# A change to a kernel

A Trainium2 kernel in raw Bass. Each change is traced through the code before it is run; then its result is given, and at the end why.

## The inputs

From the reference program:

~~~python
D_MODEL = 1024
BATCH = 1
SEQ = 512
DEPTH = 1
GRID_W = 64
CTX_LEN = 256
N_HEADS = 16
Q_RANK = 256
KV_RANK = 128
NOPE_DIM = 64
ROPE_DIM = 32
V_DIM = 64
ROPE_THETA = 10000.0
Q_BLOCK = 128
ATTN_SCALE = (NOPE_DIM + ROPE_DIM) ** -0.5
CONV_CH = D_MODEL
CONV_WIDTH = 31
CONV_HALF = CONV_WIDTH // 2
P_HEADS = 8
N_KEYS = 128
N_EXPERTS = N_KEYS * N_KEYS
P_DK = 256
P_TOPK = 16
P_CHUNK = 128
EPS = 1e-6
OFF_Q = 0
OFF_KV = Q_RANK
OFF_CONV = Q_RANK + KV_RANK + ROPE_DIM
OFF_GATE = OFF_CONV + 2 * CONV_CH
N_IN = OFF_GATE + 2 * D_MODEL
DEPTH_2 = 2
N_MIXERS = 2
N_A = (DEPTH_2 + 1) // 2
N_B = DEPTH_2 // 2
A_HEADS = 16
A_QK_DIM = 64
A_V_DIM = 64
A_KV_RANK = 256
IDX_HEADS = 8
IDX_DIM = 64
TOPK_MAX = 256
A_SPLITS = [A_HEADS * A_QK_DIM,
            A_HEADS * A_QK_DIM + A_KV_RANK,
            A_HEADS * A_QK_DIM + A_KV_RANK + IDX_HEADS * IDX_DIM,
            A_HEADS * A_QK_DIM + A_KV_RANK + IDX_HEADS * IDX_DIM + IDX_DIM]
A_IN = A_SPLITS[-1] + IDX_HEADS
def setup_inputs(seed=0):
    out = dict(first_inputs(seed))
    for name, value in second_inputs(seed + 1).items():
        if name != "x":
            out[name + "_2"] = value
    return out
def setup_inputs(seed=0):
    import zlib
    import numpy as np
    out = dict(_drawn_inputs(seed))
    spreads = {}
    factors = {'ctx': 3.555,
     'norm1_g': 5.769,
     'q_norm_g': 8.0,
     'kv_norm_g': 8.0,
     'conv_b': 6.969,
     'conv_ln_g': 5.741,
     'conv_ln_b': 8.0,
     'ada_b_2': 3.517,
     'a_kv_norm_2': 8.0,
     'b_subln_2': 8.0}
    for name, (base, spread) in spreads.items():
        noise = np.random.default_rng([zlib.crc32(name.encode()), seed]).standard_normal(out[name].shape)
        drawn = base * np.exp(spread * noise) if base else spread * noise
        out[name] = __import__('jax').numpy.asarray(drawn.astype(out[name].dtype))
    for name, factor in factors.items():
        out[name] = (out[name] * factor).astype(out[name].dtype)
    return out
~~~

## The kernel

This version passes the check below. Parts that the changes do not touch are left out, as marked.

~~~python
from contextlib import ExitStack
import numpy as np
import concourse.bass as bass
from concourse import mybir
F32 = mybir.dt.float32
F32R = mybir.dt.float32r
U32 = mybir.dt.uint32
ACT = mybir.ActivationFunctionType
ALU = mybir.AluOpType
AX = mybir.AxisListType
P = 128
D = 1024
KC = D // P
T = 512
TC = 256
TB = T // P
KEYS = T + TC
HEADS = 16
PAIRS = HEADS // 2
NOPE, ROPE, VD = 64, 32, 64
QK = NOPE + ROPE
# ... lines 22 to 29 stand in the diff
EPS1, EPS2 = 1e-6, 1e-5
NEG = -1e30
# ... lines 32 to 40 left out
RING = 4
# ... lines 42 to 45 left out
R_MLA = R_GATE + 4
R_WO = R_MLA + 2
R_PW = R_WO + 2
R_OUT = R_PW + 2
# ... lines 50 to 52 left out
R_UV = R_G + 9
R_DSA_IN = R_UV + 44
# ... lines 55 to 57 left out
R_DIFF = R_MLP1 + 16
# ... lines 59 to 61 left out
CHUNK_ROUNDS = NK // RING
# ... lines 63 to 65 left out
MODX_N = 32 + 96
# ... lines 67 to 76 left out
BIAS_Z = 640
# ... lines 78 to 82 left out
def build(nc, w_all, w_mods, w_modr, c_rows, x_t, ctx_t, pack, trig, sub_keys, rel_bias, bias_hot, b_lambda, out):
    gates_dram = nc.dram_tensor("gates_scratch", [16, P, T], F32).ap()
    peer_gate_dram = nc.dram_tensor("peer_gate_scratch", [16, P, P * 32], F32).ap()
    act_dram = nc.dram_tensor("act_scratch", [EARLY, P, RING, T], F32).ap()
    bias_row_dram = nc.dram_tensor("bias_row_scratch", [HEADS, P, BIAS_Z], F32)
    bias_rows = bias_row_dram.ap()
    with ExitStack() as ctx:
        def sem(name):
            return ctx.enter_context(nc.semaphore(name))
# ... lines 92 to 99 left out
        X = at(56, "X", [P, KC, T])
        RH = at(72, "RH", [P, KC, T], F32R)
        RL = at(88, "RL", [P, KC, T], F32R)
        sq = [at(104 + 2 * j, f"sq{j}", [P, T]) for j in range(2)]
        root = at(108, "root", [P, T])
        rinv = at(110, "rinv", [P, T])
        t_sb = [at(112 + 2 * j, f"t_sb{j}", [P, T]) for j in range(2)]
        f_sb = [at(116 + 2 * j, f"f_sb{j}", [P, T]) for j in range(2)]
        pk = at(120, "pk", [P, PACK])
        ident = at(122.5, "ident", [P, P])
        ones = at(123, "ones", [P, P])
        MOD = at(123.5, "MOD", [P, MOD_UP, 2])
        MODX = at(123.625, "MODX", [P, MODX_N])
        MOD2 = MODX[:, 32:MODX_N]
        gain = at(124.25, "gain", [P, 8, 2])
# ... lines 115 to 123 left out
        ypad = at(S, "ypad", [P, KC, T + 2 * HALF_W])
# ... lines 125 to 127 left out
        CKH = at(S + 31, "CKH", [P, KEYS], F32R)
# ... lines 129 to 141 left out
        Mg = at(S + 17, "Mg", [P, KC, T])
        gate_sb = at(S + 33, "gate_sb", [P, KC, T])
        VH = at(S + 49, "VH", [P, KC, T], F32R)
        VL = at(S + 65, "VL", [P, KC, T], F32R)
# ... lines 146 to 171 left out
        WH = [at(S + 32 + 8 * j, f"WH{j}", [P, RING, T], F32R) for j in range(2)]
        WL = [at(S + 48 + 8 * j, f"WL{j}", [P, RING, T], F32R) for j in range(2)]
        ge = [at(S + 64 + 2 * j, f"ge{j}", [P, T]) for j in range(RING)]
        wf = [at(S + 72 + 2 * j, f"wf{j}", [P, T]) for j in range(2)]
        KVH = at(S, "KVH", [P, 2, T], F32R)
# ... lines 177 to 201 left out
        Y2 = at(S + 64, "Y2", [P, KC, T])
        ps = ctx.enter_context(nc.psum_tensor("ps", [P, 8, T], F32))
        psf = ps[:].rearrange("p b t -> p (b t)")
        def bank(b, n=T):
            return psf[:, b * T:b * T + n]
        def col(name, k=0, n=1):
            c = _cols[name] + k
            return pk[:, c:c + n]
# ... lines 210 to 212 left out
        hi_done, lo_done, unit_done = sem("hi_done"), sem("lo_done"), sem("unit_done")
# ... lines 214 to 218 left out
        met = {n: sem(f"met_{n}") for n in ("pe", "act", "dve")}
        sq_done, sq_used, sums_done, root_done, rinv_done = (
            sem("sq_done"), sem("sq_used"), sem("sums_done"), sem("root_done"), sem("rinv_done"))
        norm_t, norm_f, norm_lo = sem("norm_t"), sem("norm_f"), sem("norm_lo")
        centred = sem("centred")
        x_made = sem("x_made")
# ... lines 225 to 230 left out
        s_done, max_done, exp_done, p_done, tp_done, tp_evac, pv_done, o_hi, o_lo = (
            sem("s_done"), sem("max_done"), sem("exp_done"), sem("p_done"), sem("tp_done"),
# ... lines 233 to 238 stand in the diff
        e_tp, hot_done, g_mm, g_evac = sem("e_tp"), sem("hot_done"), sem("g_mm"), sem("g_evac")
        g_out = [sem(f"g_out{j}") for j in range(2)]
        gl_in = [sem(f"gl_in{j}") for j in range(2)]
# ... lines 242 to 244 left out
        w_done, wh_done, wl_done, acc_mm, acc_done = (
            sem("w_done"), sem("wh_done"), sem("wl_done"), sem("acc_mm"), sem("acc_done"))
# ... lines 247 to 254 left out
        out_done = sem("out_done")
# ... lines 256 to 265 left out
        def meet(e, who, tally):
            tally["meet"] += 1
            e.drain().then_inc(met[who], 1)
            for n in met:
                if n != who:
                    e.wait_ge(met[n], tally["meet"])
# ... lines 272 to 282 left out
        def hi_ahead(act, r, j):
            split_hi(act, *ahead(r, j))
        def lo_ahead(dve, r, j):
            split_lo(dve, *ahead(r, j))
        def product(slot, weight_tiles, out_ap, rhs_pairs, start=True, stop=True):
            last = None
            n = len(weight_tiles)
            for x, (k, (rh, rl)) in enumerate(zip(weight_tiles, rhs_pairs)):
                nc.tensor.matmul(out_ap, w_hi[slot][:, k, :], rh, start=start and x == 0, stop=False)
                nc.tensor.matmul(out_ap, w_hi[slot][:, k, :], rl, start=False, stop=False)
                last = nc.tensor.matmul(out_ap, w_lo[slot][:, k, :], rh, start=False,
                                        stop=stop and x == n - 1)
            return last
        def slab(h, l, lo=0, n=8):
            return [(h[:, k, :], l[:, k, :]) for k in range(lo, lo + n)]
# ... lines 298 to 303 stand in the diff
                                      start=(k == 0), stop=(k == 7))
            mm.then_inc(mod_used, 1)
        def act_squares(act, tl, src, n, w, ready=None):
            for k in range(n):
                if ready is not None:
                    ready(k)
                if tl["sq"] >= 2:
                    act.wait_ge(sq_used, tl["sq"] - 1)
# ... lines 312 to 325 stand in the diff
                act.wait_ge(rinv_done, tl["root"])
            nc.scalar.activation(root[:, 0:w], bank(b, w), ACT.Sqrt, bias=eps[:, e:e + 1],
                                 scale=1.0 / (n * P)).then_inc(root_done, 1)
            tl["root"] += 1
        def dve_rinv(dve, tl, w):
            tl["root"] += 1
# ... lines 332 to 357 stand in the diff
                    if tl["lo"] >= 2:
                        act.wait_ge(norm_lo, tl["lo"] - 1)
                    nc.scalar.activation(hi(k), t_sb[g % 2][:, 0:w], func, bias=b(k), scale=a(k))
                    nc.scalar.activation(f_sb[g % 2][:, 0:w], t_sb[g % 2][:, 0:w], func, bias=b(k),
                                         scale=a(k)).then_inc(norm_f, 1)
                    tl["lo"] += 1
                else:
                    nc.scalar.activation(dst(k), t_sb[g % 2][:, 0:w], func, bias=b(k),
                                         scale=a(k)).then_inc(norm_f, 1)
                tl["f"] += 1
                tl["t"] += 1
# ... lines 369 to 386 stand in the diff
            dve.drain()
        def act_centred(act, tl):
            def ready(k):
                tl["cen"] += 1
                act.wait_ge(centred, tl["cen"])
            return ready
        xk = lambda k: X[:, k, :]
        rhk = lambda k: RH[:, k, :]
        rlk = lambda k: RL[:, k, :]
        def pe_dense8(pe, r0, evac, pairs, tl=None):
            for n in range(8):
                if n >= 4:
                    pe.wait_ge(evac, n - 3)
                pe_unit(pe, r0 + n // 4, n % 4, n % 4, pairs).then_inc(unit_done, 1)
                if tl is not None and n >= 2:
                    pe_mean(pe, tl, xk, n - 2, made=True)
            if tl is not None:
                pe_mean(pe, tl, xk, 6, made=True)
                pe_mean(pe, tl, xk, 7, made=True)
        @block.sync
        def _(sp):
# ... lines 408 to 445 left out
            for u in range(3 * RING + 1):
                weights(R_DSA_IN + u // RING, u % RING)
# ... lines 448 to 451 left out
            for j in range(1, RING):
                weights(R_DSA_IN + 3, j)
# ... lines 454 to 462 stand in the diff
            g.memset(ones[:], 1.0)
            g.memset(ident[:], 0.0)
            g.memset(eps[:, 0:1], EPS1)
            g.memset(eps[:, 1:2], EPS2)
            g.memset(ypad[:], 0.0)
# ... lines 468 to 494 left out
            for b in range(1, TB):
                pool.wait_ge(ix_scored, b)
                blk = score[b][:, b * P:(b + 1) * P]
                g.affine_select(out=blk, in_=blk, compare_op=ALU.is_ge, fill=LOWEST, base=0,
# ... lines 499 to 505 stand in the diff
                            pool.wait_ge(att[a]["mx"], 8 * (p - 1))
                        src = bass.AP(bias_row_dram, (2 * p + m) * P * BIAS_Z + P - 1,
                                      [[BIAS_Z - 1, P], [1, T]])
                        pool.dma_start(Tb[2 * (p % 2) + m][:], src).then_inc(
# ... lines 510 to 513 left out
        def act_residual_norm(act, tl, r0, layer, which):
            for n in range(8):
# ... lines 516 to 523 stand in the diff
            if (layer, which) != (1, 1):
                act_affine(act, tl, KC, T, ACT.Identity, lambda k: gain[:, k, 0:1],
                           lambda k: shift[:, k:k + 1], hi=rhk)
# ... lines 527 to 534 stand in the diff
        def unit_count(a, p, x):
            r, j = unit_at(a, p, x)
            return RING * r + j + 1
        def act_attention(act, tl, a):
            sc, A = nc.scalar, att[a]
            turns = (8, 4)[a]
            def query_out(p):
                act.wait_ge(unit_done, unit_count(a, p, (0, 2)[a]))
                sc.activation(q2[p % 2][:], bank(7), ACT.Copy, scale=SCALE2).then_inc(A["q_ev"], 1)
            def key_out(p):
                act.wait_ge(A["k_mm"], p + 1) if a == 0 else act.wait_ge(unit_done, unit_count(a, p, 0))
                sc.activation(k2[p % 2][:], bank(2), ACT.Copy).then_inc(A["k_ev"], 1)
            def value_out(p):
                act.wait_ge(unit_done, unit_count(a, p, 1))
# ... lines 549 to 667 left out
                diff_out(PAIRS - 1)
# ... lines 669 to 675 stand in the diff
                    act.wait_ge(unit_done, RING * r + j + 1)
                    act.wait_ge(L["sq"], 16 * i + max(n - 1, 0))
                    sc.activation(t_sb[n % 2][:], bank(j), ACT.Relu).then_inc(L["free"], 1)
                    act.wait_ge(L["sq"], 16 * i + n + 1)
                    sc.activation(HH[:, n, :], f_sb[n % 2][:], ACT.Copy).then_inc(L["hh"], 1)
# ... lines 681 to 683 left out
        def _(act):
# ... lines 685 to 687 left out
            sc.activation(cvec[:].rearrange("p a b -> p (a b)"), col("c", 0, 32), ACT.Silu).then_inc(cvec_done, 1)
# ... lines 689 to 748 left out
            with act.Fori(0, 2) as i:
                for pp in range(4):
# ... lines 751 to 777 left out
                    act.wait_ge(pv_done, 2 * p + 2)
# ... lines 779 to 806 stand in the diff
                sc.activation(sc_sb[g][:].rearrange("p b k -> p (b k)"), bank(6 + g % 2),
                              ACT.Copy).then_inc(sc_evac, 1)
            def queries_out(i, r):
                for j in range(RING):
                    g = RING * i + j
                    hi_ahead(act, r, j)
                    act.wait_ge(unit_done, RING * r + j + 1)
# ... lines 814 to 906 left out
            act_gelus(R_UV + 3 * LATE - 4, CHUNK_ROUNDS - 1)
            for x in range(CHUNK_ROUNDS - 2 * LATE + 2):
                q, r = 2 * LATE - 1 + x, R_UV + 3 * LATE - 2 + x
                if q < CHUNK_ROUNDS:
# ... lines 911 to 922 stand in the diff
                hi_ahead(act, R_DSA_IN + n // 4, n % 4)
                act.wait_ge(unit_done, RING * R_DSA_IN + n + 1)
                dst = kvT[:, n, :] if n < 2 else iqT[:, n - 2, :] if n < 6 else ikT[:] if n == 6 else None
                if dst is not None:
                    sc.activation(dst, bank(n), ACT.Copy).then_inc(ix_evac, 1)
# ... lines 928 to 933 left out
            act_affine(act, tl, 2, T, ACT.Identity, lambda k: col("a_kv_norm", k), lambda k: 0.0,
                       hi=lambda k: KVH[:, k, :])
# ... lines 936 to 1067 left out
        def dve_residual_norm(dve, tl, r0, layer, which, evac):
            v = nc.vector
            g0 = 48 * layer + 16
            v.tensor_scalar(gain[:, :, 1], MOD2[:, g0:g0 + 8], 1.0, None, ALU.add)
            dve.drain()
            for n in range(8):
                lo_ahead(dve, r0 + n // 4, n % 4)
                dve.wait_ge(unit_done, RING * r0 + n + 1)
                v.tensor_scalar(f_sb[0][:], bank(n % 4), gain[:, n, 1:2], None, ALU.mult).then_inc(evac, 1)
                dve.drain()
                v.scalar_tensor_tensor(X[:, n, :], X[:, n, :], ALPHA, f_sb[0][:], ALU.mult,
                                       ALU.add).then_inc(x_made, 1)
                dve.drain()
            dve_post(dve, tl, layer, which)
# ... lines 1082 to 1090 stand in the diff
                g = gain[:, :, 0]
                v.tensor_scalar(g, MOD2[:, s0 + 8:s0 + 16], 1.0, None, ALU.add)
                dve.drain()
                v.tensor_tensor(shift[:], g, col("ln_b", c, 8), ALU.mult)
# ... lines 1095 to 1113 stand in the diff
                dve.drain()
                for k in range(KC):
                    v.tensor_scalar(X[:, k, :], X[:, k, :], col("ln_b", c + k),
                                    ALPHA if which == 0 else 1.0, ALU.add, ALU.mult)
        def dve_attention(dve, tl, a):
# ... lines 1119 to 1211 left out
            else:
                diff_rinv(PAIRS - 1)
                dve.drain()
                diff_scaled(PAIRS - 1)
# ... lines 1216 to 1228 stand in the diff
                    dve.wait_ge(L["hh"], 16 * i + n + 1)
                    v.tensor_tensor(HL[:, n, :], f_sb[n % 2][:], HH[:, n, :].bitcast(F32),
                                    ALU.subtract).then_inc(L["hl"], 1)
                for n in range(16):
                    lo_ahead(dve, r0 + i * 8 + 4 + n // 4, n % 4)
# ... lines 1234 to 1240 stand in the diff
            tl = Tally()
            v = nc.vector
# ... lines 1243 to 1274 left out
            def taps(c, lo, hi):
                for t in range(lo, min(hi, CONV_W)):
                    w = pk[:, bass.ds(c * CONV_W + (_cols["conv_w"] + t), 1)]
                    y = ypad[:, c, t:t + T]
                    acc = f_sb[t % 2]
                    if t == 0:
                        dve.wait_ge(tap_done, 32 * c)
                        ins = v.tensor_scalar(acc[:], y, w, pk[:, bass.ds(c + _cols["conv_b"], 1)],
# ... lines 1283 to 1323 left out
            with dve.Fori(0, 2) as i:
                for pp in range(4):
# ... lines 1326 to 1352 left out
                    for n in range(8):
# ... lines 1354 to 1359 left out
                        if n % 2:
                            x = 4 * pp + n // 2
                            dve_mod(dve, x % 2, i * 8 + (x // 2 + 1), MODX[:, bass.ds(i * 16 + x, 1)])
                    normalised(7)
                    if pp == 3:
                        low_part(p)
                        store_conv(i + 6)
# ... lines 1367 to 1402 stand in the diff
            for c in range(2, RING):
                lo_ahead(dve, R_UP + 4, c)
            iob = iota[:].unsqueeze(1).to_broadcast([P, 8, P])
            with dve.Fori(0, 8) as i:
# ... lines 1407 to 1571 left out
                    down_last(r, q)
# ... lines 1573 to 1586 stand in the diff
            v.memset(relb[BUCKETS:BUCKETS + 1, :], NEG).then_inc(relb_made, 1)
            for n in range(8):
                in_lo(R_DSA_IN + n // 4, n % 4)
            dve.drain()
            v.tensor_tensor(MOD2[:, 48:96], MOD2[:, 48:96], col("ada_b", 48, 48), ALU.add)
            dve_rinv(dve, tl, T)
# ... lines 1593 to 1631 left out
            v.tensor_reduce(lam[:, 0:2], ss[0][:, 0:128].rearrange("p (a b) -> p a b", a=2), AX.X,
                            ALU.add).then_inc(lam_exp, 1)
            dve.wait_ge(lam_exp, 2)
            v.tensor_tensor(lam[:, 4:5], lam[:, 2:3], lam[:, 3:4], ALU.subtract)
            v.tensor_scalar(lam[:, 5:6], col("b_subln"), 1.0 - LAM_INIT, None, ALU.mult)
            dve.drain()
            v.tensor_scalar(lam[:, 4:5], lam[:, 4:5], LAM_INIT, None, ALU.add)
            dve.drain()
            dve_attention(dve, tl, 1)
            meet(dve, "dve", tl)
# ... lines 1642 to 1660 stand in the diff
                if lo + n == 8:
                    ins.then_inc(unit_done, 1)
            def latent_keys(p):
# ... lines 1664 to 1666 left out
                pe.wait_ge(lo_done, RING * r + j + 1)
                product(j, (0, 1), bank(2), kv).then_inc(A["k_mm"], 1)
            def latent_values(p):
                r, j = unit_at(a, p, 1)
                product(j, (2, 3), bank(3), kv).then_inc(unit_done, 1)
# ... lines 1672 to 1679 left out
            def flip(p):
                pe.wait_ge(A["v_ev"], p + 1)
                pe.wait_ge(A["k_ev"], p + 1)
                for c in range(TB):
                    ins = nc.tensor.transpose(bank(2)[:, c * P:(c + 1) * P],
# ... lines 1685 to 1696 left out
            def turn(p, x):
                b = x % 4
                src = P2[x % 4] if a == 0 else P2[2 * x % 4]
# ... lines 1700 to 1702 left out
                for c in range(b + 1):
                    ins = nc.tensor.transpose(bank(4 + x % 2)[:, c * P:(c + 1) * P],
# ... lines 1705 to 1800 left out
            else:
# ... lines 1802 to 1811 stand in the diff
                    if g == 0:
# ... lines 1813 to 1818 stand in the diff
            mm = nc.tensor.matmul
# ... lines 1820 to 1830 left out
            main = slab(RH, RL)
# ... lines 1832 to 1862 left out
            with pe.Fori(0, 2) as i:
                for pp in range(4):
# ... lines 1865 to 1891 left out
                    def turn(n):
# ... lines 1893 to 1897 left out
                        for c in range(6):
                            ins = nc.tensor.transpose(bank(4, KEYS)[:, c * P:(c + 1) * P],
                                                      Pm[n % 3][:, c * P:(c + 1) * P], ident[:])
                        ins.then_inc(tp_done, 1)
                    def values(m):
# ... lines 1903 to 1905 left out
                        for c in range(6):
                            ins = mm(ps[VD * m:VD * m + VD, 6, :], Vk[:, c, VD * m:VD * m + VD],
                                     PT[:, c, :], start=(c == 0), stop=(c == 5))
                        ins.then_inc(pv_done, 1)
# ... lines 1910 to 1919 left out
                    if pp < 3:
# ... lines 1921 to 1938 stand in the diff
                if g >= 2:
                    pe.wait_ge(sc_evac, g - 1)
                for b in range(TB):
                    ins = mm(bank(6 + g % 2)[:, b * P:(b + 1) * P], qs[g % 2][:, b * P:(b + 1) * P],
                             SK[:, g, :], start=True, stop=True)
                ins.then_inc(sc_done, 1)
            def queries(i, r):
                for j in range(RING):
# ... lines 1947 to 1953 stand in the diff
                pe.wait_ge(up_free, RING * n + c + 1)
                pe_unit(pe, r, c, c, main).then_inc(unit_done, 1)
# ... lines 1956 to 1958 left out
            def down(r, par, q):
                for h in range(2):
                    pe.wait_ge(wl_done, RING * q + 2 * h + 2)
                    pe.wait_ge(lo_done, RING * r + 2 * h + 2)
                    for d in range(8):
                        x = 8 * h + d
                        if x >= 4:
                            pe.wait_ge(acc_done, 16 * q + x - 3)
                        else:
                            pe.wait_ge(acc_done, 16 * q)
                        for c in (2 * h, 2 * h + 1):
                            ins = product(c, (d,), bank(4 + d % 4), [(WH[par][:, c, :], WL[par][:, c, :])],
# ... lines 1971 to 1988 left out
            for m in range(3):
                for b in range(TB):
                    ins = nc.tensor.transpose(bank(4 + m)[:, b * P:(b + 1) * P],
# ... lines 1992 to 1996 left out
            with pe.Fori(0, 8) as i:
                for s in range(16):
                    pe.wait_ge(hot_done, 8 * i + s // 2 + 1)
                    pe.wait_ge(g_evac, 16 * i + max(s - 3, 0))
                    for x in range(4):
                        k = 4 * (s % 2) + x
                        ins = mm(bank(4 + s % 4)[:, x * P:(x + 1) * P], A1[s // 2 % 4][:, k, :],
                                 B1[s // 2 % 4][:, k, :], start=True, stop=True)
                    ins.then_inc(g_mm, 1)
# ... lines 2006 to 2013 left out
            with pe.Fori(1, LATE - 1) as m:
                down(m * 3 + (R_UV + 1), 0, 2 * m)
                up(m * 3 + (R_UV + 2), m + (EARLY + 1))
# ... lines 2017 to 2027 stand in the diff
                ins = nc.tensor.transpose(bank(5)[:, b * IDX_H:(b + 1) * IDX_H],
                                          iwT[0:IDX_H, b * P:(b + 1) * P], ident[0:IDX_H, 0:IDX_H])
            ins.then_inc(iw_tp, 1)
            pe.wait_ge(bias_tables, 32)
            pe.wait_ge(relb_made, 1)
            mm(ps[0:HEADS, 6, :], relb[:], hotz[:, 0:T], start=True, stop=True)
# ... lines 2034 to 2036 left out
            for b in range(1, TB):
                for h in range(IDX_H):
# ... lines 2039 to 2042 left out
                    mm(bank(n % 4, (b + 1) * P), iqT[o:o + 64, h // 2, b * P:(b + 1) * P],
                       ikT[o:o + 64, 0:(b + 1) * P], start=True, stop=True).then_inc(ix_mm, 1)
            meet(pe, "pe", tl)
# ... lines 2046 to 2060 stand in the diff
    r = np.repeat(np.arange(rows), GRID_W)
    c = np.tile(np.arange(GRID_W), rows)
# ... lines 2063 to 2169 left out
~~~

## The check

Each version is built for the chip and then run in the instruction-level simulator with its race detector on. The run must end, and the outputs must be finite and agree with the reference within bounds. A version can fail by a data race, a semaphore race, a deadlock, NaN or inf, wrong values, a read of memory that it has not written, or a refusal by the build. The simulator fills memory that was never written with NaN and refuses most reads of bytes that still belong to an earlier tile.

## Change 1, to the kernel above

~~~diff
--- before.py
+++ after.py
@@ -22,8 +22,7 @@
 CONV_W = 31
 HALF_W = CONV_W // 2
 PEER_H, TOPK, NK = 8, 16, 128
-MEET_G = 10
-MEETS = 24
+NORM_TILES = 78
 IDX_H = 8
 SEL = 128
 FF = 4096
@@ -233,6 +232,7 @@
             sem("tp_evac"), sem("pv_done"), sem("o_hi"), sem("o_lo"))
         tap_done = sem("tap_done")
         wo_evac, pw_evac, out_evac, m_hi = sem("wo_evac"), sem("pw_evac"), sem("out_evac"), sem("m_hi")
+        m_lo = sem("m_lo")
         gate_in = sem("gate_in")
         q_ready, sc_done, sc_evac = sem("q_ready"), sem("sc_done"), sem("sc_evac")
         z_ready, z_exp = sem("z_ready"), sem("z_exp")
@@ -298,6 +298,13 @@
         def pe_unit(pe, r, j, b, pairs, start=True, stop=True):
             pe.wait_ge(lo_done, RING * r + j + 1)
             return product(j, range(8), bank(b), pairs, start, stop)
+        def pe_fresh(pe, tl, r, j, b, pairs):
+            pe.wait_ge(lo_done, RING * r + j + 1)
+            for k in range(8):
+                tl["lo"] += 1
+                pe.wait_ge(norm_lo, tl["lo"])
+                ins = product(j, (k,), bank(b), pairs[k:k + 1], start=(k == 0), stop=(k == 7))
+            return ins
         def pe_mod(pe, out_ap, tile):
             for k in range(8):
                 mm = nc.tensor.matmul(out_ap, tile[:, k, :], cvec[:, k, 0:2],
@@ -312,14 +319,17 @@
                 nc.scalar.activation(sq[tl["sq"] % 2][:, 0:w], src(k), ACT.Square).then_inc(sq_done, 1)
                 tl["sq"] += 1
         def pe_sums(pe, tl, n, w, b=4):
-            if tl["root"]:
-                pe.wait_ge(root_done, tl["root"])
-            tl["root"] += 1
             for k in range(n):
-                pe.wait_ge(sq_done, tl["sq"] + 1)
-                nc.tensor.matmul(bank(b, w), ones[:], sq[tl["sq"] % 2][:, 0:w], start=(k == 0),
-                                 stop=(k == n - 1)).then_inc(sq_used, 1)
-                tl["sq"] += 1
+                pe_sum(pe, tl, k, n, w, b)
+        def pe_sum(pe, tl, k, n, w, b=4):
+            if k == 0:
+                if tl["root"]:
+                    pe.wait_ge(root_done, tl["root"])
+                tl["root"] += 1
+            pe.wait_ge(sq_done, tl["sq"] + 1)
+            nc.tensor.matmul(bank(b, w), ones[:], sq[tl["sq"] % 2][:, 0:w], start=(k == 0),
+                             stop=(k == n - 1)).then_inc(sq_used, 1)
+            tl["sq"] += 1
         def act_root(act, tl, n, w, e, b=4):
             act.wait_ge(sq_used, tl["sq"])
             if tl["root"]:
@@ -332,26 +342,26 @@
             dve.wait_ge(root_done, tl["root"])
             nc.vector.reciprocal(rinv[:, 0:w], root[:, 0:w]).then_inc(rinv_done, 1)
             dve.drain()
+        def dve_scale(dve, tl, src, k, w):
+            g = tl["t"]
+            if g >= 2:
+                dve.wait_ge(norm_f, g - 1)
+            nc.vector.tensor_tensor(t_sb[g % 2][:, 0:w], src(k), rinv[:, 0:w], ALU.mult).then_inc(norm_t, 1)
+            tl["t"] += 1
+        def dve_low(dve, tl, hi, lo, k, w):
+            dve.wait_ge(norm_f, tl["f"] + 1)
+            nc.vector.tensor_tensor(lo(k), f_sb[tl["f"] % 2][:, 0:w], hi(k).bitcast(F32),
+                                    ALU.subtract).then_inc(norm_lo, 1)
+            tl["f"] += 1
         def dve_scaled(dve, tl, src, n, w, hi=None, lo=None):
-            def low(k):
-                dve.wait_ge(norm_f, tl["f"] + k + 1)
-                nc.vector.tensor_tensor(lo(k), f_sb[(tl["f"] + k) % 2][:, 0:w], hi(k).bitcast(F32),
-                                        ALU.subtract).then_inc(norm_lo, 1)
             for k in range(n):
-                g = tl["f"] + k
-                if g >= 2:
-                    dve.wait_ge(norm_f, g - 1)
-                nc.vector.tensor_tensor(t_sb[g % 2][:, 0:w], src(k), rinv[:, 0:w],
-                                        ALU.mult).then_inc(norm_t, 1)
+                dve_scale(dve, tl, src, k, w)
                 if hi is not None and k:
-                    low(k - 1)
+                    dve_low(dve, tl, hi, lo, k - 1, w)
             if hi is not None:
-                low(n - 1)
-                tl["lo"] += n
-            tl["f"] += n
-            tl["t"] += n
-        def act_affine(act, tl, n, w, func, a, b, hi=None, dst=None):
-            for k in range(n):
+                dve_low(dve, tl, hi, lo, n - 1, w)
+        def act_affine(act, tl, n, w, func, a, b, hi=None, dst=None, k0=0):
+            for k in range(k0, k0 + n):
                 g = tl["f"]
                 act.wait_ge(norm_t, tl["t"] + 1)
                 if hi is not None:
@@ -369,18 +379,18 @@
         def pe_means(pe, tl, src):
             for k in range(KC):
                 pe_mean(pe, tl, src, k)
-        def pe_mean(pe, tl, src, k, made=False):
+        def pe_mean(pe, tl, src, k, made=False, b=5):
             if made:
                 tl["made"] += 1
                 pe.wait_ge(x_made, tl["made"])
-            mm = nc.tensor.matmul(bank(5), ones[:], src(k), start=(k == 0), stop=(k == KC - 1))
+            mm = nc.tensor.matmul(bank(b), ones[:], src(k), start=(k == 0), stop=(k == KC - 1))
             if k == KC - 1:
                 mm.then_inc(sums_done, 1)
                 tl["mean"] += 1
-        def dve_centre(dve, tl, src):
+        def dve_centre(dve, tl, src, b=5):
             tl["mean"] += 1
             dve.wait_ge(sums_done, tl["mean"])
-            nc.vector.tensor_scalar(rinv[:], bank(5), 1.0 / D, None, ALU.mult)
+            nc.vector.tensor_scalar(rinv[:], bank(b), 1.0 / D, None, ALU.mult)
             dve.drain()
             for k in range(KC):
                 nc.vector.tensor_tensor(src(k), src(k), rinv[:], ALU.subtract).then_inc(centred, 1)
@@ -454,9 +464,10 @@
             with sp.Fori(R_DSA_IN + 4, ROUNDS + 1) as r:
                 for j in range(RING):
                     weights(r, j)
-            sp.wait_ge(met["act"], MEETS)
-            sp.dma_start(out, X[:]).then_inc(out_done, 16)
-            sp.wait_ge(out_done, 16)
+            for k in range(KC):
+                sp.wait_ge(norm_f, NORM_TILES - KC + k + 1)
+                sp.dma_start(out[:, k, :], X[:, k, :]).then_inc(out_done, 16)
+            sp.wait_ge(out_done, 16 * KC)
         @block.gpsimd
         def _(pool):
             g = nc.gpsimd
@@ -499,7 +510,8 @@
                                 pattern=[[-1, P]], channel_multiplier=1).then_inc(ix_masked, 1)
             pool.wait_ge(bias_out, 16)
             for a in range(2):
-                pool.wait_ge(met["dve"], (MEET_G + 4, MEET_G + 9)[a])
+                if a:
+                    pool.wait_ge(unit_done, RING * R_DIFF)
                 for p in range(PAIRS):
                     for m in range(2):
                         if p >= 2:
@@ -516,8 +528,6 @@
                 hi_ahead(act, r0 + n // 4, n % 4)
             act_post(act, tl, layer, which)
         def act_post(act, tl, layer, which):
-            sc = nc.scalar
-            meet(act, "act", tl)
             act_squares(act, tl, xk, KC, T, act_centred(act, tl))
             act_root(act, tl, KC, T, 1)
             c = (layer * 2 + which) * 8
@@ -527,8 +537,6 @@
             else:
                 act_affine(act, tl, KC, T, ACT.Identity, lambda k: col("ln_g", c + k),
                            lambda k: col("ln_b", c + k), dst=xk)
-                act.drain()
-            meet(act, "act", tl)
         def unit_at(a, p, x):
             u = (2, 3)[a] * p + x
             return (R_DSA, R_DIFF)[a] + u // RING, u % RING
@@ -669,7 +677,7 @@
         def act_mlp(act, tl, a, r0):
             sc, L = nc.scalar, mlp[a]
             act.drain().then_inc(L["free"], RING)
-            with act.Fori(0, 2) as i:
+            for i in range(2):
                 for n in range(16):
                     r, j = r0 + i * 8 + n // 4, n % 4
                     hi_ahead(act, r, j)
@@ -779,28 +787,41 @@
                     sc.activation(RH[:, p, :], bank(6), ACT.Copy).then_inc(o_hi, 1)
             meet(act, "act", tl)
             act.dma_start(gate_sb[:], gates_dram[0:8].rearrange("k p t -> p k t")).then_inc(gate_in, 16)
-            for n in range(8):
-                hi_ahead(act, R_WO + n // 4, n % 4)
-            act_squares(act, tl, lambda k: ypad[:, k, 0:T], KC, T, act_centred(act, tl))
+            yk = lambda k: ypad[:, k, 0:T]
+            centred_y = act_centred(act, tl)
+            def swish(k):
+                act_affine(act, tl, 2, T, ACT.Silu, lambda k: col("conv_ln_g", k),
+                           lambda k: col("conv_ln_b", k), hi=lambda k: VH[:, k, :], k0=k)
+            hi_ahead(act, R_WO, 0)
+            act_squares(act, tl, lambda k: yk(k), 4, T, centred_y)
+            hi_ahead(act, R_WO, 1)
+            act_squares(act, tl, lambda k: yk(k + 4), 4, T, centred_y)
+            hi_ahead(act, R_WO, 2)
             act_root(act, tl, KC, T, 0)
+            hi_ahead(act, R_WO, 3)
+            swish(0)
+            hi_ahead(act, R_WO + 1, 0)
+            swish(2)
+            act.wait_ge(wo_evac, 4)
+            act.dma_start(gate_sb[:, 0:4], gates_dram[8:12].rearrange("k p t -> p k t")).then_inc(gate_in, 16)
+            hi_ahead(act, R_WO + 1, 1)
+            swish(4)
+            hi_ahead(act, R_WO + 1, 2)
+            swish(6)
+            hi_ahead(act, R_WO + 1, 3)
             act.wait_ge(wo_evac, 8)
-            act.dma_start(gate_sb[:], gates_dram[8:16].rearrange("k p t -> p k t")).then_inc(gate_in, 16)
-            act_affine(act, tl, KC, T, ACT.Silu, lambda k: col("conv_ln_g", k),
-                       lambda k: col("conv_ln_b", k), hi=lambda k: VH[:, k, :])
-            meet(act, "act", tl)
+            act.dma_start(gate_sb[:, 4:8], gates_dram[12:16].rearrange("k p t -> p k t")).then_inc(gate_in, 16)
             for n in range(8):
                 hi_ahead(act, R_PW + n // 4, n % 4)
                 act.wait_ge(pw_evac, n + 1)
                 sc.activation(RH[:, n, :], Mg[:, n, :], ACT.Copy).then_inc(m_hi, 1)
-            meet(act, "act", tl)
             for n in range(8):
                 hi_ahead(act, R_OUT + n // 4, n % 4)
-            meet(act, "act", tl)
-            act_squares(act, tl, xk, KC, T)
+                act.wait_ge(out_evac, n + 1)
+                act_squares(act, tl, lambda k: X[:, n, :], 1, T)
             act_root(act, tl, KC, T, 0)
             act_affine(act, tl, KC, T, ACT.Identity, lambda k: gain[:, k, 0:1],
                        lambda k: MODX[:, 8 + k:9 + k], hi=rhk)
-            meet(act, "act", tl)
             act.dma_start(SK[:], sub_keys).then_inc(keys_in, 16)
             def scores_out(g):
                 act.wait_ge(sc_done, g + 1)
@@ -911,12 +932,12 @@
                     act_down(r, [(q, q % 2, 0), (q, q % 2, 1)], [(q, q % 2, 2), (q, q % 2, 3)])
                 else:
                     act_down(r, [], [])
-            meet(act, "act", tl)
-            act_squares(act, tl, xk, KC, T)
+            for k in range(KC):
+                act.wait_ge(x_made, k + 1)
+                act_squares(act, tl, lambda x: X[:, k, :], 1, T)
             act_root(act, tl, KC, T, 0)
             act_affine(act, tl, KC, T, ACT.Identity, lambda k: gain[:, k, 0:1],
                        lambda k: MOD2[:, k:k + 1], hi=rhk)
-            meet(act, "act", tl)
             act.dma_start(hotz[:], bias_hot).then_inc(bias_tables, 16)
             act.dma_start(relb[0:BUCKETS, :], rel_bias).then_inc(bias_tables, 16)
             for n in range(8):
@@ -1082,9 +1103,6 @@
         def dve_post(dve, tl, layer, which):
             v = nc.vector
             last = (layer, which) == (1, 1)
-            if which == 1:
-                g0 = 48 * layer + 40
-                v.tensor_scalar(gain[:, :, 1], MOD2[:, g0:g0 + 8], 1.0, None, ALU.add)
             c = (layer * 2 + which) * 8
             if not last:
                 s0 = 48 * layer + 24 if which == 0 else 48
@@ -1095,19 +1113,13 @@
                 dve.drain()
                 v.tensor_tensor(g, g, col("ln_g", c, 8), ALU.mult)
                 v.tensor_tensor(shift[:], shift[:], MOD2[:, s0:s0 + 8], ALU.add)
-            meet(dve, "dve", tl)
-            if which == 1:
-                for k in range(KC):
-                    v.scalar_tensor_tensor(X[:, k, :], Y2[:, k, :], gain[:, k, 1:2], X[:, k, :],
-                                           ALU.mult, ALU.add).then_inc(x_made, 1)
-            dve_centre(dve, tl, xk)
+                dve.drain()
+            dve_centre(dve, tl, xk, 5 if which == 0 else 0)
             dve_rinv(dve, tl, T)
             if last:
                 dve_scaled(dve, tl, xk, KC, T)
             else:
                 dve_scaled(dve, tl, xk, KC, T, rhk, rlk)
-            meet(dve, "dve", tl)
-            if not last:
                 for k in range(KC):
                     v.scalar_tensor_tensor(X[:, k, :], X[:, k, :], col("ln_g", c + k), rinv[:],
                                            ALU.mult, ALU.mult)
@@ -1216,13 +1228,14 @@
                 diff_low(PAIRS - 1)
         def dve_mlp(dve, tl, a, r0):
             v, L = nc.vector, mlp[a]
-            v.memset(Y2[:], 0.0)
+            g0 = 48 * a + 40
+            v.tensor_scalar(gain[:, :, 1], MOD2[:, g0:g0 + 8], 1.0, None, ALU.add)
             dve.drain()
-            with dve.Fori(0, 2) as i:
+            for i in range(2):
                 for n in range(16):
                     lo_ahead(dve, r0 + i * 8 + n // 4, n % 4)
                     dve.wait_ge(L["free"], RING + 16 * i + n + 1)
-                    if n >= 2:
+                    if 16 * i + n >= 2:
                         dve.wait_ge(L["hh"], 16 * i + n - 1)
                     v.tensor_tensor(f_sb[n % 2][:], t_sb[n % 2][:], t_sb[n % 2][:],
                                     ALU.mult).then_inc(L["sq"], 1)
@@ -1234,7 +1247,13 @@
                     if n % 2:
                         d = n // 2
                         dve.wait_ge(unit_done, RING * (r0 + i * 8 + 4 + n // 4) + n % 4 + 1)
-                        v.tensor_tensor(Y2[:, d, :], Y2[:, d, :], bank(4 + d % 4), ALU.add).then_inc(L["acc"], 1)
+                        if i == 0:
+                            v.tensor_copy(Y2[:, d, :], bank(4 + d % 4)).then_inc(L["acc"], 1)
+                        else:
+                            v.tensor_tensor(Y2[:, d, :], Y2[:, d, :], bank(4 + d % 4), ALU.add).then_inc(L["acc"], 1)
+                            dve.drain()
+                            v.scalar_tensor_tensor(X[:, d, :], Y2[:, d, :], gain[:, d, 1:2], X[:, d, :],
+                                                   ALU.mult, ALU.add).then_inc(x_made, 1)
             dve.drain()
         @block.vector
         def _(dve):
@@ -1367,36 +1386,46 @@
             dve.drain()
             v.tensor_tensor(MODX[:, 0:MLA_MODS], MODX[:, 0:MLA_MODS], col("b_mod", MOD_UP, MLA_MODS), ALU.add)
             meet(dve, "dve", tl)
+            yk = lambda k: ypad[:, k, 0:T]
+            vhk = lambda k: VH[:, k, :]
+            vlk = lambda k: VL[:, k, :]
+            dve_centre(dve, tl, yk)
             dve.wait_ge(gate_in, 16)
             for n in range(8):
                 lo_ahead(dve, R_WO + n // 4, n % 4)
                 dve.wait_ge(unit_done, RING * R_WO + n + 1)
                 v.tensor_tensor(Mg[:, n, :], bank(n % 4), gate_sb[:, n, :], ALU.mult).then_inc(wo_evac, 1)
-            yk = lambda k: ypad[:, k, 0:T]
-            dve_centre(dve, tl, yk)
-            dve_rinv(dve, tl, T)
-            dve_scaled(dve, tl, yk, KC, T, lambda k: VH[:, k, :], lambda k: VL[:, k, :])
-            meet(dve, "dve", tl)
-            dve.wait_ge(gate_in, 32)
+                if n == 2:
+                    dve_rinv(dve, tl, T)
+                    dve_scale(dve, tl, yk, 0, T)
+                if 3 <= n < 7:
+                    for k in (2 * n - 5, 2 * n - 4):
+                        if k < KC:
+                            dve_scale(dve, tl, yk, k, T)
+                        dve_low(dve, tl, vhk, vlk, k - 1, T)
+            def merged_low(n):
+                dve.wait_ge(m_hi, n + 1)
+                v.tensor_tensor(RL[:, n, :], Mg[:, n, :], RH[:, n, :].bitcast(F32),
+                                ALU.subtract).then_inc(m_lo, 1)
             for n in range(8):
+                if n % 4 == 0:
+                    dve.wait_ge(gate_in, 32 + 4 * n)
                 lo_ahead(dve, R_PW + n // 4, n % 4)
                 dve.wait_ge(unit_done, RING * R_PW + n + 1)
                 v.tensor_tensor(f_sb[0][:], bank(n % 4), gate_sb[:, n, :], ALU.mult)
                 dve.drain()
                 v.tensor_tensor(Mg[:, n, :], Mg[:, n, :], f_sb[0][:], ALU.add).then_inc(pw_evac, 1)
-                dve.wait_ge(m_hi, n + 1)
-                v.tensor_tensor(RL[:, n, :], Mg[:, n, :], RH[:, n, :].bitcast(F32), ALU.subtract)
-            meet(dve, "dve", tl)
+                if n:
+                    merged_low(n - 1)
+            merged_low(7)
+            v.scalar_tensor_tensor(gain[:, :, 0], MODX[:, 16:24], 1.0, col("norm2_g", 0, 8), ALU.add, ALU.mult)
             for n in range(8):
                 lo_ahead(dve, R_OUT + n // 4, n % 4)
                 dve.wait_ge(unit_done, RING * R_OUT + n + 1)
                 v.scalar_tensor_tensor(X[:, n, :], bank(n % 4), MODX[:, n:n + 1], X[:, n, :],
                                        ALU.mult, ALU.add).then_inc(out_evac, 1)
-            v.scalar_tensor_tensor(gain[:, :, 0], MODX[:, 16:24], 1.0, col("norm2_g", 0, 8), ALU.add, ALU.mult)
-            meet(dve, "dve", tl)
             dve_rinv(dve, tl, T)
             dve_scaled(dve, tl, xk, KC, T, rhk, rlk)
-            meet(dve, "dve", tl)
             dve_retrieve(dve, tl)
             meet(dve, "dve", tl)
             dve.wait_ge(e_tp, 4)
@@ -1573,14 +1602,13 @@
             dve.drain()
             for k in range(KC):
                 v.scalar_tensor_tensor(X[:, k, :], Y[:, k, :], MODX[:, 24 + k:25 + k], X[:, k, :],
-                                       ALU.mult, ALU.add)
+                                       ALU.mult, ALU.add).then_inc(x_made, 1)
             v.tensor_tensor(MOD2[:, 0:48], MOD2[:, 0:48], col("ada_b", 0, 48), ALU.add)
             dve.drain()
             v.scalar_tensor_tensor(gain[:, :, 0], MOD2[:, 8:16], 1.0, col("final_g", 0, 8), ALU.add, ALU.mult)
-            meet(dve, "dve", tl)
+            dve.drain()
             dve_rinv(dve, tl, T)
             dve_scaled(dve, tl, xk, KC, T, rhk, rlk)
-            meet(dve, "dve", tl)
             for k in range(KC):
                 v.scalar_tensor_tensor(X[:, k, :], X[:, k, :], col("final_g", k), rinv[:],
                                        ALU.mult, ALU.mult)
@@ -1642,19 +1670,16 @@
             dve_residual_norm(dve, tl, R_BWO, 1, 0, bwo_evac)
             dve_mlp(dve, tl, 1, R_MLP2)
             dve_post(dve, tl, 1, 1)
-        def pe_post(pe, tl, layer, which):
-            meet(pe, "pe", tl)
-            if which == 1:
-                for k in range(KC):
-                    pe_mean(pe, tl, xk, k, made=True)
-            pe_sums(pe, tl, KC, T)
-            meet(pe, "pe", tl)
         def pe_attention(pe, tl, a):
             A, mm = att[a], nc.tensor.matmul
             turns, main = (8, 4)[a], slab(RH, RL)
             kv = slab(KVH, KVL, 0, 2)
             def part(p, x, b, lo, n):
                 r, j = unit_at(a, p, x)
+                if a == 1 and p == 0 and x == 0:
+                    if lo == 0:
+                        pe_fresh(pe, tl, r, j, b, main).then_inc(unit_done, 1)
+                    return
                 if lo == 0:
                     pe.wait_ge(lo_done, RING * r + j + 1)
                 ins = product(j, range(lo, lo + n), bank(b), main[lo:lo + n], start=(lo == 0), stop=(lo + n == 8))
@@ -1802,10 +1827,13 @@
                 diff_sums(PAIRS - 1)
         def pe_mlp(pe, tl, a, r0):
             L, main = mlp[a], slab(RH, RL)
-            with pe.Fori(0, 2) as i:
+            for i in range(2):
                 for n in range(16):
                     pe.wait_ge(L["free"], 16 * i + n + 1)
-                    pe_unit(pe, r0 + i * 8 + n // 4, n % 4, n % 4, main).then_inc(unit_done, 1)
+                    if i == 0 and n == 0:
+                        pe_fresh(pe, tl, r0, 0, 0, main).then_inc(unit_done, 1)
+                    else:
+                        pe_unit(pe, r0 + i * 8 + n // 4, n % 4, n % 4, main).then_inc(unit_done, 1)
                 for n in range(16):
                     d, g = n // 2, n % 2
                     pe.wait_ge(L["hl"], 16 * i + 16) if n == 0 else None
@@ -1813,6 +1841,9 @@
                         pe.wait_ge(L["acc"], 8 * i + max(d - 3, 0))
                     pe_unit(pe, r0 + i * 8 + 4 + n // 4, n % 4, 4 + d % 4, slab(HH, HL, 8 * g),
                             start=(g == 0), stop=(g == 1)).then_inc(unit_done, 1)
+                    if i == 1 and g == 1 and d:
+                        pe_mean(pe, tl, xk, d - 1, made=True, b=0)
+            pe_mean(pe, tl, xk, KC - 1, made=True, b=0)
         @block.tensor
         def _(pe):
             tl = Tally()
@@ -1921,18 +1952,40 @@
                         first_queries(i, pp + 1)
                     values(1)
             meet(pe, "pe", tl)
-            pe_dense8(pe, R_WO, wo_evac, main)
-            pe.wait_ge(wo_evac, 8)
-            yk = lambda k: ypad[:, k, 0:T]
-            pe_means(pe, tl, yk)
-            pe_sums(pe, tl, KC, T)
-            meet(pe, "pe", tl)
-            pe_dense8(pe, R_PW, pw_evac, slab(VH, VL))
-            meet(pe, "pe", tl)
-            pe_dense8(pe, R_OUT, out_evac, main)
-            meet(pe, "pe", tl)
-            pe_sums(pe, tl, KC, T)
-            meet(pe, "pe", tl)
+            tl["lo"] += KC + KC + 4
+            pe_means(pe, tl, lambda k: ypad[:, k, 0:T])
+            for n in range(8):
+                if n >= 4:
+                    pe.wait_ge(wo_evac, n - 3)
+                pe_unit(pe, R_WO + n // 4, n % 4, n % 4, main).then_inc(unit_done, 1)
+                if n in (1, 2):
+                    for k in range(4 * n - 4, 4 * n):
+                        pe_sum(pe, tl, k, KC, T)
+            for n in range(8):
+                if n < 4:
+                    pe.wait_ge(wo_evac, n + 5)
+                else:
+                    pe.wait_ge(pw_evac, n - 3)
+                if n == 0:
+                    pe_fresh(pe, tl, R_PW, 0, 0, slab(VH, VL)).then_inc(unit_done, 1)
+                else:
+                    pe_unit(pe, R_PW + n // 4, n % 4, n % 4, slab(VH, VL)).then_inc(unit_done, 1)
+            pe.wait_ge(lo_done, RING * R_OUT + 1)
+            pe.wait_ge(pw_evac, 5)
+            for k in range(8):
+                pe.wait_ge(m_lo, k + 1)
+                ins = product(0, (k,), bank(0), main[k:k + 1], start=(k == 0), stop=(k == 7))
+            ins.then_inc(unit_done, 1)
+            for n in range(1, 8):
+                if n < 4:
+                    pe.wait_ge(pw_evac, n + 5)
+                else:
+                    pe.wait_ge(out_evac, n - 3)
+                pe_unit(pe, R_OUT + n // 4, n % 4, n % 4, main).then_inc(unit_done, 1)
+                if n >= 2:
+                    pe_sum(pe, tl, n - 2, KC, T)
+            for k in (6, 7):
+                pe_sum(pe, tl, k, KC, T)
             pe.wait_ge(keys_in, 16)
             def scores_of(g):
                 pe.wait_ge(q_ready, g + 1)
@@ -1947,7 +2000,11 @@
                     g = RING * i + j
                     if g >= 2:
                         pe.wait_ge(q_ready, g - 1)
-                    pe_unit(pe, r, j, 4 + g % 2, main).then_inc(unit_done, 1)
+                    if g == 0:
+                        pe.wait_ge(root_done, tl["root"])
+                        pe_fresh(pe, tl, r, j, 4, main).then_inc(unit_done, 1)
+                    else:
+                        pe_unit(pe, r, j, 4 + g % 2, main).then_inc(unit_done, 1)
                     if g:
                         scores_of(g - 1)
             def up_one(r, n, c):
@@ -2017,11 +2074,15 @@
                 down(m * 3 + (R_UV + 3), 1, 2 * m + 1)
             for x in range(CHUNK_ROUNDS - 2 * LATE + 2):
                 down(R_UV + 3 * LATE - 2 + x, x % 2, 2 * LATE - 2 + x)
-            meet(pe, "pe", tl)
+            pe.wait_ge(acc_done, 16 * CHUNK_ROUNDS)
+            tl["made"] += KC
             pe_sums(pe, tl, KC, T)
-            meet(pe, "pe", tl)
-            for n in range(8):
+            pe_fresh(pe, tl, R_DSA_IN, 0, 0, main).then_inc(unit_done, 1)
+            for n in range(1, 8):
+                if n == 4:
+                    pe.wait_ge(root_done, tl["root"])
                 pe_unit(pe, R_DSA_IN + n // 4, n % 4, n, main).then_inc(unit_done, 1)
+            tl["lo"] += 2
             pe.wait_ge(ix_evac, 8)
             pe_sums(pe, tl, 2, T)
             for b in range(TB):
@@ -2046,15 +2107,15 @@
             pe_attention(pe, tl, 0)
             meet(pe, "pe", tl)
             pe_dense8(pe, R_AWO, awo_evac, slab(OH, OL), tl)
-            pe_post(pe, tl, 0, 0)
+            pe_sums(pe, tl, KC, T)
             pe_mlp(pe, tl, 0, R_MLP1)
-            pe_post(pe, tl, 0, 1)
+            pe_sums(pe, tl, KC, T)
             pe_attention(pe, tl, 1)
             meet(pe, "pe", tl)
             pe_dense8(pe, R_BWO, bwo_evac, slab(OH, OL), tl)
-            pe_post(pe, tl, 1, 0)
+            pe_sums(pe, tl, KC, T)
             pe_mlp(pe, tl, 1, R_MLP2)
-            pe_post(pe, tl, 1, 1)
+            pe_sums(pe, tl, KC, T)
     return nc
 def rope_tables():
     rows = T // GRID_W
~~~

### Trace

1. Hunks in order.
- Constants: `MEET_G` and `MEETS` go, `NORM_TILES = 78` comes.
- `m_lo` is a new semaphore.
- `pe_fresh` waits `norm_lo` tile by tile; `pe_sum` is cut out of `pe_sums`.
- `dve_scale`/`dve_low` are split out; `act_affine` gets `k0`.
- `pe_mean`/`dve_centre` get a bank argument.
- SP stores `out` in eight DMAs behind `norm_f`.
- Pool's `met["dve"]` waits go; for a=1 a `unit_done` wait comes.
- `act_post`, `dve_post` and `pe_post` lose two meets each.
- The MLP becomes a Python loop. It copies into `Y2` on i=0 and adds into X on i=1, with means in bank 0.
- The WO/PW/OUT stage loses four meets per engine. `gate_sb` is reloaded in two halves on `gate_in`.
- The DSA norm loses two meets per engine and gets `x_made` waits.

2. Are the meets still paired? WO to norm2: ACT drops 4, DVE 4, PE 4. DSA norm: 2 each. Posts: 2 each per call. The tallies stay equal. Whether a left-out line waits on an absolute `met` value is not printed.

3. Does 78 match? Tiles before WO: 8 + 8 + 2 + 1 + 1 = 20 (the PE's `KC + KC + 4`). Conv 8 gives 28, norm2 36, DSA 44, `a_kv_norm` 46, four posts 78. SP waits 71 to 78, each raised by the ACT write of that X tile. The one store wait is for all 128. The output side holds. The 20 itself rests on unprinted lines.

4. PE `tl["lo"]`: 20, conv `pe_fresh` 28, norm2 36, DSA 44, `+= 2` 46, MLP1 54, DIFF part 62, MLP2 70. Each `pe_fresh` meets the eight lows of the norm just before it, so no off-by-one appears.

5. WO stage, can it deadlock? PE: means, unit 0, unit 1, sums 0-3, unit 2, sums 4-7. ACT: `hi_ahead` 0, squares 0-3, `hi_ahead` 1, squares 4-7, `hi_ahead` 2, root. Square 2 needs `sq_used` for square 0, which the PE gives after unit 1; unit 1 needs at most `hi_ahead` 0. DVE at n=2 runs `dve_rinv`, and root needs sums 7 after unit 2, whose hi part precedes. At n=3 DVE does scale 1, low 0, scale 2, low 1, while `swish(0)` supplies `norm_f` for tiles 0 and 1. At n=4: tiles 3, 4 and lows 2, 3 against `swish(2)`. At n=6: scale 7, lows 6, 7 against `swish(6)`, preceded by `hi_ahead(R_WO + 1, 2)`. No cycle.

6. `gate_sb` on `gate_in`. Load 1 takes it to 16, and DVE waits `gate_in` 16 before any WO product. ACT then does `act.wait_ge(wo_evac, 4)` and issues load 2 into `gate_sb[:, 0:4]` (+16). After `swish(4)`, `swish(6)` and `act.wait_ge(wo_evac, 8)` it issues load 3 into `gate_sb[:, 4:8]` (+16). The overwrites are safe, because `wo_evac` 4 and 8 follow DVE's reads.

7. Is DVE's read of the first half safe? `if n % 4 == 0: dve.wait_ge(gate_in, 32 + 4 * n)`: n=0 waits 32, n=4 waits 48. Does load 2 finish before load 3 can add to the count? That needs a wait on `gate_in` 32 ahead of load 3's issue. ACT has none. Its only wait there is `wo_evac` 8, and DVE's products for n=4..7 read the old `gate_sb[:, 4:8]`, behind `gate_in` 16 alone; `wo_evac` 8 therefore does not imply load 2. The swish waits (`norm_t`, `norm_lo`) do not either.

8. So both loads can be in flight with one semaphore. The Trainium skill's DMA page says a DMA's increments come from up to 16 engines finishing independently, that completion is not FIFO per issuing engine, and that a threshold on a semaphore shared by two in-flight DMAs can pass before the earlier one has landed. Example: load 2 has posted 12, load 3 has posted 4, the count is 32, and DVE's n=0 product reads `gate_sb[:, 0]` with part of load 2 missing. The wait for 32 can be met by increments of either DMA. The wait for 48 is a full total and is sound. In the old code only one load followed the first, issued after the first was consumed.

9. Remaining places. PW: unit n<4 waits `wo_evac` n+5, so banks 0-3 are drained. RH is rewritten by ACT after `pw_evac` n+1, behind PE's last WO unit. OUT unit 0 waits `m_lo` k+1, and m_lo follows `m_hi`. Bank 0 is covered by `pw_evac` 5. This closes.

10. Norm2: ACT squares X[n] behind `out_evac` n+1. `gain[:, :, 0]` is written before DVE's eight updates of X[n], a reciprocal and a drain, before the first `norm_t`. Query 0 into bank 4 waits `root_done`, so ACT's Sqrt has read it.

11. MLP: is Y2 ordered between i=0 and i=1? The PE at i=1, d=0 waits `acc` 8, and its `unit_done` gates DVE. The X update has a drain after the add. Means go to bank 0, whose last Relu precedes `hl` 32; `x_made` totals 8 for DSA, 8 per dense stage and 8 per MLP, matching `made`. `dve_centre` reads bank 0 in the which=1 posts.

12. DSA: ACT waits `x_made` k+1; PE waits all of `acc_done` before bank 4 and banks 0-7. Unit 4 waits `root_done`. This stands.

13. Pool: for a=0 only `bias_out` and the masks precede the `Tb` loads, for a=1 `unit_done` at `RING * R_DIFF`. Where `Tb` lies is in left-out lines; a possible overlap with selection scratch or with `Y2` cannot be judged.

14. Weighing: the printed code gives one definite fault, met early in the run: the wait `gate_in` >= 32 while two DMAs raise the semaphore unordered. The bytes of the first half are also unordered with DVE's read as a consequence, but the root is the ambiguous wait. The `Tb` question is later and open. The forecast is a semaphore race on `gate_in`.

Verdict before the run: it fails with a semaphore race (chance of passing: 17 in 100).

### Result

The version failed with a semaphore race.

~~~text
SemaphoreRace: Activation (I-1658) increments semaphore 163:gate_in from 32 to 48 and is not ordered after DVE (I-7621)'s wait for it >= 32, which can be met by Activation (I-1631) (incremented it to 32) and also by this update: on hardware the wait may pass after either.
~~~

## Trying a fix

Steps 7 and 8 found it: Activation I-1631 is load 2, I-1658 is load 3, and DVE I-7621 is the n=0 wait for `gate_in` >= 32. A repair must order load 3 after load 2's completion; Activation can wait before issuing it.

~~~diff
--- before.py
+++ after.py
@@ -811,4 +811,5 @@
             hi_ahead(act, R_WO + 1, 3)
             act.wait_ge(wo_evac, 8)
+            act.wait_ge(gate_in, 32)
             act.dma_start(gate_sb[:, 4:8], gates_dram[12:16].rearrange("k p t -> p k t")).then_inc(gate_in, 16)
             for n in range(8):
~~~

Load 3 can now add to `gate_in` only after load 2 has brought it to 32, so DVE's wait has one meaning and the 48 stays a full total. Load 2 depends on nothing after the new wait, so no deadlock arises. The eight stores on `out_done` are awaited only in total. The main risk is a hidden fault: the place of `Tb`, after Pool lost its `met` waits, rests on left-out lines. Chance of passing: 75 in 100.

The patched version passed the check.

The pass confirms that no second fault was hidden behind the first in the simulator; the patched version was not run on a chip. The patch cures the fault: load 3's increments now follow load 2's full total. It gives up the overlap of the two reloads. A separate semaphore for load 3, with DVE's n=4 wait moved to it, would keep that overlap. So the try's "must order load 3 after load 2's completion" holds only while both loads raise `gate_in` and DVE's n=0 wait asks for 32, not for the full total. The forecast's remark on `Tb` was a stated doubt about left-out lines.

## Why change 1 failed

The deciding rule is in the message and in the Trainium skill's DMA page: a DMA's 16 increments come from engines that finish independently, so two in-flight DMAs on one semaphore can meet a threshold early. A chip could therefore multiply by stale gates at n=0 (not run). Before the change, `gate_sb` was reloaded with one DMA behind `wo_evac` 8.

The trace in hindsight. The forecast was right. Steps 7 and 8 decided it, and they hold. Step 7's "Its only wait there is `wo_evac` 8" did not weigh the unprinted waits inside `hi_ahead`; the message shows that they do not supply the missing order. Its "That needs a wait on `gate_in` 32" is stricter than the rule: load 3 would also be safe if it were issued after DVE's own wait for 32 had passed. Recounted from the printed lines and found to agree: the four, two and two meets dropped, the 78 norm tiles and the `norm_lo` tallies 20 to 70, given the 20 of step 3. Steps 2, 3 and 13 rested on left-out lines, as they said, and step 5's "unit 1 needs at most `hi_ahead` 0" rests on the unprinted `ahead`. The patched version keeps all of these and passes the check, which settles them for the simulator only, the open `Tb` question included.

To carry over. When one DMA is split into several that raise the same semaphore, check for each intermediate threshold that the next DMA is issued only after something that implies the earlier one completed; only the full total is safe otherwise.
